# A change to a kernel

A Trainium2 kernel in raw Bass. Each change is traced through the code before it is run; then its result is given, and at the end why.

## The inputs

From the reference program:

~~~python
D_MODEL = 1024
BATCH = 1
SEQ = 1024
DEPTH = 1
DEC_BATCH = 8
DEC_SEQ = 4
PAST_LEN = 1024
PAGE_SIZE = 128
HEAD_DIM = 64
NSA_HEADS = 8
NSA_GROUPS = 2
NSA_HPG = NSA_HEADS // NSA_GROUPS
RET_HEADS = 4
RET_DK = 64
RET_DV = 64
MEM_HEADS = 4
N_MEM = 256
CMP_BLK = 32
CMP_STRIDE = 16
CMP_HID = 256
SLC_BLK = 64
N_SEL = 16
WINDOW = 512
Q_BLK = 128
RET_CHUNK = 128
N_EXPERTS = 32
TOP_K = 4
D_FF = 1024
SWIGLU_LIMIT = 7.0
SWIGLU_ALPHA = 1.702
MOE_BLK = 128
EPS = 1e-6
NEG = -1e30
BIG = 1e9
ROPE_BASE = 10000.0
SLC_RATIO = SLC_BLK // CMP_STRIDE
CMP_OVL = CMP_BLK // CMP_STRIDE - 1
NSA_Q_COLS = NSA_HEADS * HEAD_DIM
NSA_KV_COLS = 2 * NSA_GROUPS * HEAD_DIM
NSA_GATE_COLS = 3 * NSA_HEADS
RET_QK_COLS = RET_HEADS * RET_DK
RET_V_COLS = RET_HEADS * RET_DV
MEM_Q_COLS = MEM_HEADS * HEAD_DIM
SPLIT_SIZES = (NSA_Q_COLS, NSA_KV_COLS, NSA_KV_COLS, NSA_KV_COLS, NSA_GATE_COLS,
               RET_QK_COLS, RET_QK_COLS, RET_V_COLS, RET_V_COLS, MEM_Q_COLS)
~~~

The reference program's inputs, by name, type and shape:

~~~text
x_prompt: float32 [1, 1024, 1024]
x_sample: float32 [8, 4, 1024]
mem_prompt: float32 [1, 256, 1024]
cache_cmp_kv: float32 [1, 80, 128, 2, 2, 64]
cache_slc_kv: float32 [1, 80, 128, 2, 2, 64]
cache_win_kv: float32 [1, 8, 512, 2, 2, 64]
state_ret: float32 [1, 8, 4, 64, 64]
cache_mem_kv: float32 [1, 8, 256, 2, 4, 64]
page_table: int32 [8, 8]
norm1_g: float32 [1, 1024]
w_in: float32 [1, 1024, 2584]
q_norm_g: float32 [1, 64]
k_norm_cmp_g: float32 [1, 64]
k_norm_slc_g: float32 [1, 64]
k_norm_win_g: float32 [1, 64]
cmp_pe_k: float32 [1, 32, 64]
cmp_w1_k: float32 [1, 2048, 256]
cmp_w2_k: float32 [1, 256, 64]
cmp_pe_v: float32 [1, 32, 64]
cmp_w1_v: float32 [1, 2048, 256]
cmp_w2_v: float32 [1, 256, 64]
ret_norm_g: float32 [1, 64]
mem_norm_g: float32 [1, 1024]
w_mem_kv: float32 [1, 1024, 512]
mem_q_norm_g: float32 [1, 64]
mem_k_norm_g: float32 [1, 64]
w_out: float32 [1, 1024, 1024]
norm2_g: float32 [1, 1024]
w_router: float32 [1, 1024, 32]
b_router: float32 [1, 32]
w_up: float32 [1, 32, 1024, 2048]
b_up: float32 [1, 32, 2048]
w_down: float32 [1, 32, 1024, 1024]
b_down: float32 [1, 32, 1024]
~~~

## The kernel

This version passes the check below. Parts that the changes do not touch are left out, as marked.

~~~python
import concourse.bass as bass
from concourse import mybir
from contextlib import ExitStack
ALU = mybir.AluOpType
ACT = mybir.ActivationFunctionType
AX = mybir.AxisListType
F32 = mybir.dt.float32
BF16 = mybir.dt.bfloat16
I32 = mybir.dt.int32
P = 128
D = 1024
KC = D // P
S = 1024
PT = S // P
DB, QS = 8, 4
SR = DB * QS
T = S + SR
NT = PT + 1
HD = 64
G, HPG = 2, 4
NMEM = 256
MT = NMEM // P
IN = 2584
# ... lines 24 to 26 left out
NCMP = 63
HID = 256
PAGES, PAGE = 8, 128
POOL_PAGES = (1, 4, 7)
ACT_PAGES = (2, 5)
WIN = 512
NE, TOPK, FF = 32, 4, 1024
# ... lines 34 to 46 left out
def shape_tables():
# ... lines 48 to 79 left out
    for pair in range(2):
# ... lines 81 to 87 left out
    ds = np.zeros((P, 4, SR))
# ... lines 89 to 94 left out
    for half in range(2):
# ... lines 96 to 112 left out
    at, packed = {}, []
# ... lines 114 to 117 left out
    for names in (early, late + tuple(n for n in tab if n not in early + late)):
        cols, off = [], 0
# ... lines 120 to 123 left out
        packed.append(np.ascontiguousarray(np.concatenate(cols, 1)))
# ... lines 125 to 132 left out
    pass
def rows(t):
    return SR if t == PT else P
# ... lines 136 to 149 stand in the diff
    for jt in range(4):
        eng.dma_start(rows_of[:, jt].rearrange("p a (r d) -> p r a d", r=2)[:, r], prompt[:, jt, r]).then_inc(semaphore[0], 16)
def phase_project(nc, k):
    i, o, at, C = k.i, k.o, k.at, k.C
# ... lines 154 to 158 left out
    pg = lambda t: 4 * min(t, NT) + max(t - NT, 0)
    with ExitStack() as ctx:
        sb = lambda n, s, d=F32: ctx.enter_context(nc.sbuf_tensor(n, s, d))
        ps = lambda n, s, d=F32: ctx.enter_context(nc.psum_tensor(n, s, d))
        sem = k.sem
# ... lines 164 to 173 left out
        sTm = k.buT[:].rearrange("p (h n) -> p h n", h=4)
# ... lines 175 to 180 left out
        xT = [ps(f"xTp{j}", [P, 4, P]) for j in range(2)]
# ... lines 182 to 188 left out
        s_x = sem("x_loaded")
# ... lines 190 to 197 left out
        s_out = [sem(f"z_stored{j}") for j in range(2)]
        s_dc, s_g0 = sem("project_dve_chain"), sem("gains_ready")
        s_gr, s_gt = sem("gain_rows_loaded"), sem("gain_rows_turned")
# ... lines 201 to 210 left out
        def _(sp):
            def load_x(t):
                if t >= 1:
                    sp.wait_ge(s_xs, t)
                sp.dma_start(xb[:rows(t), :], xsrc(t)).then_inc(s_x, 16)
# ... lines 216 to 224 left out
            with nc.allow_non_contiguous_dma(reason="gain vectors, small"):
                sp.dma_start(gx[:, 1, :], i["mem_norm_g"].rearrange("l (c p) -> p (l c)", p=P)).then_inc(s_c, 16)
                for j, n in enumerate(("q_norm_g", "mem_q_norm_g")):
                    for half in range(2):
                        sp.dma_start(gq[64 * half:64 * half + 64, j:j + 1], i[n].rearrange("l d -> d l")).then_inc(s_c, 16)
            load_w(2)
            sp.dma_start(C[:, P:], i["tables_a"][:, P:]).then_inc(s_c, 16)
            for j, n in enumerate(("k_norm_slc_g", "k_norm_win_g", "mem_k_norm_g")):
                sp.dma_start(ghead[:, j, :], i[n].broadcast_to([P, HD])).then_inc(s_c, 16)
            sp.dma_start(k.tok[:], i["tokens"]).then_inc(s_c, 16)
            sp.dma_start(k.pages[:], i["page_table"].rearrange("(o b) p -> o (b p)", o=1)).then_inc(s_c, 16)
            for n in range(3, len(SL)):
                load_w(n)
            for t in range(NA):
                if t == 2:
                    with nc.allow_non_contiguous_dma(reason="position encodings and gain, small"):
                        for j, n in enumerate(("k", "v")):
                            sp.dma_start(k.pe_c[:, j, :], i[f"cmp_pe_{n}"][0].rearrange("(c r) d -> (r d) c", r=2)).then_inc(k.s_enc, 16)
                        for half in range(2):
                            sp.dma_start(k.gkc[64 * half:64 * half + 64, :], i["k_norm_cmp_g"].rearrange("l d -> d l")).then_inc(k.s_enc, 16)
# ... lines 245 to 249 left out
                if t == PT:
                    for j in range(2):
                        sp.wait_ge(s_out[j], stored(PT - 2 + j))
# ... lines 253 to 266 left out
                elif t == PT:
# ... lines 268 to 271 left out
                else:
                    if t == NT:
                        sp.wait_ge(s_o, PT)
                        sp.wait_ge(s_pt, pg(PT) + 4)
                        wk = i["cmp_w1_k"][0].rearrange("(c p) h -> p c h", p=P)
                        sp.dma_start(k.buT[:].rearrange("p (c h) -> p c h", h=HID), wk[:, 13:15]).then_inc(k.s_key_w, 16)
                        sp.dma_start(k.bdT[:].rearrange("p (c h) -> p c h", h=HID), wk[:, 15:16]).then_inc(k.s_key_w, 16)
# ... lines 279 to 285 stand in the diff
            for t in range(NA):
                R, zz = rows(t), z[t % 2]
# ... lines 288 to 297 left out
                if t == PT:
                    for j in range(2):
                        pool.wait_ge(s_out[j], stored(PT - 2 + j))
# ... lines 301 to 307 stand in the diff
            def pre(t):
                R = rows(t)
# ... lines 310 to 312 left out
                for c in range(KC):
                    mm = nc.tensor.transpose(xT[c // 4][:, c % 4, :R], xs[:R, c * P:(c + 1) * P], ident[:R, :R])
                mm.then_inc(s_xT, 1)
            def project(t):
                R = rows(t)
                pe.wait_ge(s_xnT, 2 * t + (2 if t else 1))
                for n, (c0, cn) in enumerate(slices(t)):
# ... lines 320 to 387 left out
            def retention_scores(t):
                pe.wait_ge(s_ptev, pg(t) + 4)
# ... lines 390 to 418 left out
            nc.tensor.transpose(oR[:, 0:KC], gain_rows, ident[:KC, :KC]).then_inc(s_gt, 1)
# ... lines 420 to 429 left out
        def _(act):
            def pre(t):
                R = rows(t)
                act.wait_ge(s_x, 16 * (t + 1))
# ... lines 434 to 438 left out
            def evict_z(t):
# ... lines 440 to 444 left out
                for n, (c0, cn) in enumerate(slices(t)):
                    s = zs(t) + n
                    act.wait_ge(s_zmm, s + 1)
                    if n == 0 and t >= 2:
                        act.wait_ge(s_out[t % 2], stored(t - 2))
# ... lines 450 to 452 left out
                        else:
                            act.wait_ge(s_pt, pg(t - 1))
                            act.wait_ge(s_rot, min(t - 1, NT))
                    nc.scalar.copy(zz[:R, c0:c0 + cn], zp[s % 2][:R, :cn]).then_inc(s_zev, 1)
# ... lines 457 to 463 left out
            def evict_sample():
# ... lines 465 to 468 left out
                act.wait_ge(s_out[t % 2], stored(t - 2))
                act.wait_ge(s_pool, t - 1)
                act.wait_ge(s_o, t - 1)
                for n in range(4):
                    nc.scalar.copy(zz[:SR, 512 * n:512 * n + 512], zp[0][32 * n:32 * n + 32, :]).then_inc(s_zev, 1)
# ... lines 474 to 480 left out
            def squares(t):
# ... lines 482 to 485 left out
                elif t >= 1:
                    act.wait_ge(s_pt, pg(t - 1) + (2 if t - 1 < NT else 1))
# ... lines 488 to 496 left out
            def evict_post(t, step):
# ... lines 498 to 500 left out
                if step == 2:
                    act.wait_ge(s_pt, g + 1)
                    if t >= NT:
                        nc.scalar.copy(k.mkT[:, :, (t - NT) * P:(t - NT + 1) * P], pt[g % 2][:, 0:2, :]).then_inc(s_ptev, 1)
# ... lines 505 to 511 left out
                if step == 3 and t < NT:
                    act.wait_ge(s_pt, g + 3)
                    nc.scalar.copy(k.rT[:, 0:4, :R], pt[g % 2][:, :, :R]).then_inc(s_ptev, 1)
                    act.wait_ge(s_pt, g + 4)
                    nc.scalar.copy(k.rT[:, 4:6, :R], pt[(g + 1) % 2][:, 0:2, :R]).then_inc(s_ptev, 1)
# ... lines 517 to 530 left out
        def _(dve):
            n_dc = [0]
            def link(ins):
                n_dc[0] += 1
                ins.then_inc(s_dc, 1)
                dve.wait_ge(s_dc, n_dc[0])
# ... lines 537 to 551 left out
            def norm(t):
# ... lines 553 to 556 left out
                nc.vector.tensor_scalar(hss[:R, 0, :], hss[:R, 0, :], 1.0 / HD, EPS, ALU.mult, ALU.add).then_inc(s_hms, 1)
# ... lines 558 to 578 left out
                if t >= 1:
                    dve.wait_ge(s_pt, pg(t))
# ... lines 581 to 594 left out
            def retention(t):
                dve.wait_ge(s_sT, t + 1)
                nc.vector.tensor_tensor(sTm, sTp[:], C[:, at["dmaskT"]].rearrange("p (h n) -> p h n", h=4), ALU.mult).then_inc(s_sTm, 1)
# ... lines 598 to 609 left out
            dve.wait_ge(s_gt, 1)
# ... lines 611 to 613 left out
            for t in range(NA):
                if t == 1:
                    dve.wait_ge(s_c, 16 * 11)
                    nc.vector.tensor_scalar(gq[:], gq[:], HD ** -0.5, None, ALU.mult).then_inc(s_g0, 1)
# ... lines 618 to 628 left out
def phase_compress(nc, k):
    i, o, at, C, B = k.i, k.o, k.at, k.C, k.B
    SEQ = [("T", 0, 0), ("T", 0, 1), ("M", 0, 0, 0), ("M", 0, 0, 1), ("M", 0, 1, 0), ("M", 0, 1, 1),
           ("M", 1, 0, 0), ("M", 1, 0, 1), ("S", 0, 0), ("S", 0, 1), ("M", 1, 1, 0), ("N", 0, 0), ("M", 1, 1, 1), ("S", 1, 0),
           ("M", 2, 0, 0), ("N", 1, 0), ("M", 2, 0, 1), ("S", 1, 1), ("M", 2, 1, 0), ("S", 2, 0), ("M", 2, 1, 1), ("N", 2, 0), ("S", 2, 1)]
    with ExitStack() as ctx:
# ... lines 635 to 659 stand in the diff
        raw, sq, rt = sb("kc_raw", [P, 252]), sb("kc_sq", [P, 252]), sb("kc_rt", [P, 252])
        tp = [ps(f"ctp{j}", [P, 4, P]) for j in range(3)]
        acc = [ps(f"cacc{j}", [P, 512]) for j in range(2)]
        ret_o = [t[:SR, 0, :].rearrange("p (i n) -> p i n", i=2) for t in tp[1:]]
        kcp, vcp, bp = ps("kcp", [P, 512]), ps("vcp", [P, 512]), ps("cbp", [P, 512])
        s_w = [k.s_key_w, sem("value_weights_loaded")]
        s_s, s_x, s_xo = sem("cmp_small_loaded"), k.s_pairs, k.s_pool_pairs
        s_xa = [None] + [sem(f"act_pairs_loaded{j}") for j in range(2)]
        s_t, s_te = sem("pairs_transposed"), [sem("pairs_evicted_dve"), sem("pairs_evicted_act")]
        s_b, s_be = sem("pe_bias_done"), sem("pe_bias_evicted")
        s_m, s_g = sem("hidden_done"), sem("gelu_done")
# ... lines 671 to 674 left out
        s_l, s_z, s_q, s_rs, s_rm, s_ro, s_rd = (sem("state_loaded"), sem("qxi_zeroed"), sem("qxi_spread"), sem("s_ret_scores"),
                                                 sem("s_ret_masked"), sem("s_ret_out"), sem("s_ret_delta"))
        s_sg, s_rms, s_rrt, s_st, s_out, s_gt = (sem("silu_sigmoid"), sem("ret_mean_square"), sem("ret_root"), sem("state_updated"),
                                           sem("state_stored"), sem("gates_ready_ret"))
# ... lines 679 to 695 stand in the diff
            sp.dma_start(B[:, 0:first_b], i["tables_b"][:, 0:first_b]).then_inc(s_tb, 16)
            for done, value in k.z_stored:
                sp.wait_ge(done, value)
# ... lines 699 to 719 stand in the diff
            for e in range(2):
                act.dma_start(k.value_w[e], wv[:, e:12:2]).then_inc(s_w[1], 16)
            for op, gi, kv, *half in SEQ:
                nb = SRC[gi][1]
                if op == "T":
                    act.wait_ge(s_t, 2 * kv + 2)
                    nc.scalar.copy(by_phase(xT[kv][:, 1, :]), in_order(tp[(2 * kv + 1) % 3])).then_inc(s_te[1], 1)
                if (op, gi, kv) == ("T", 0, 1):
                    for done, value in k.z_stored:
                        act.wait_ge(done, value)
# ... lines 730 to 751 stand in the diff
                    nc.scalar.activation(sq[:, :nn], raw[:, :nn], ACT.Square).then_inc(s_sq, 1)
                    act.wait_ge(s_ms, gi + 1)
                    nc.scalar.activation(rt[:, :nn], rt[:, :nn], ACT.Sqrt).then_inc(s_rt, 1)
# ... lines 755 to 759 left out
        def _(pe):
            ident = C[:, at["ident"]]
            def retention():
# ... lines 763 to 778 left out
                mm.then_inc(s_rd, 1)
# ... lines 780 to 784 left out
            for op, gi, kv, *half in SEQ:
                b0, nb = SRC[gi]
                if op == "T":
                    if kv == 0:
                        pe.wait_ge(s_x[0], 64)
                        pe.wait_ge(s_xo[0], 64)
# ... lines 791 to 798 left out
                if op == "M" and gi == 0:
                    hh = half[0]
# ... lines 801 to 813 left out
                    if n >= 2:
                        pe.wait_ge(s_g, n - 1)
                    for jj in range(16):
                        c0 = 64 * (jj % 8) + jj // 8
                        mm = nc.tensor.matmul(acc[n % 2][:, :126].rearrange("p (g n) -> p g n", n=NCMP),
                                              w1[kv][jj][:, hh * P:hh * P + P], xT[kv][:, :, c0:c0 + NCMP], start=(jj == 0), stop=(jj == 15))
                    mm.then_inc(s_m, 1)
                    if hh == 0:
# ... lines 822 to 826 left out
                    if kv == 1 and hh == 1:
                        retention()
# ... lines 829 to 859 stand in the diff
                            pe.wait_ge(s_kc, gi)
                        for g in range(G):
                            for hh in range(2):
                                mm = nc.tensor.matmul(kcp[64 * g:64 * g + 64, :nb * NCMP].rearrange("p (b n) -> p b n", n=NCMP),
                                                      w2[:, 0, hh, :], h4(hh)[:, g], start=(hh == 0), stop=(hh == 1))
                        mm.then_inc(s_k, 1)
                    else:
                        if gi >= 1:
                            pe.wait_ge(s_vc, gi)
                        for b in range(nb):
                            for g in range(G):
                                for hh in range(2):
# ... lines 872 to 881 left out
        def _(dve):
            n_dc = [0]
            def link(ins):
                n_dc[0] += 1
                ins.then_inc(s_dc, 1)
                dve.wait_ge(s_dc, n_dc[0])
            parts = ((P, slice(0, PT), 0, 4 * PT), (SR, slice(PT, NT), 4 * PT, 4 * NT))
            def sample_operands():
# ... lines 890 to 895 left out
                for h in range(4):
                    last = nc.vector.tensor_tensor(vz[:, h], k.rvs[:, h * 64:h * 64 + 64].unsqueeze(1).broadcast_to([SR, DB, HD]),
                                                   bc(B[:SR, at["ofrow"]], HD), ALU.mult)
                last.then_inc(s_q, 1)
                dve.wait_ge(s_rs, 1)
                dm = B[:SR, at["dmaskTs"]].rearrange("p (i a n) -> p a i n", a=2, i=2)
                so = sTm[:].rearrange("p (i a) n -> p a i n", a=2)
                nc.vector.tensor_tensor(so[:, 0], ret_s[0][:], dm[:, 0], ALU.mult)
                nc.vector.tensor_tensor(so[:, 1], ret_s[1][:], dm[:, 1], ALU.mult).then_inc(s_rm, 1)
# ... lines 905 to 920 stand in the diff
                    last = nc.vector.tensor_copy(k.oret[:SR, PT, :].rearrange("p (i a e) -> p a i e", i=2, a=2)[:, a], ret_o[a][:])
                last.then_inc(s_rc, 1)
                dve.wait_ge(s_rd, 1)
                for m in range(2):
                    f = st[:, m].rearrange("p b e -> p (b e)")
                    last = nc.vector.scalar_tensor_tensor(out=f, in0=f, scalar=C[:, at["decay"]][:, 2 + m:3 + m], in1=ret_d[m][:],
                                                          op0=ALU.mult, op1=ALU.add)
                last.then_inc(s_st, 1)
            def mean_squares():
                for R, ts, a, b in parts:
# ... lines 931 to 933 left out
                    nc.vector.tensor_scalar(ms[:R, a:b], ms[:R, a:b], 1.0 / HD, EPS, ALU.mult, ALU.add).then_inc(s_rms, 1)
            def gates():
                dve.wait_ge(s_sg, 2)
                dve.wait_ge(s_gn, 16)
                for R, ts, a, b in parts:
                    hv = lambda x: x[:R, ts].rearrange("p t (h d) -> p (t h) d", d=64)
                    link(nc.vector.tensor_tensor(k.rg[:R, ts], k.rg[:R, ts], silu[:R, ts], ALU.mult))
                    last = nc.vector.tensor_tensor(hv(k.rg), hv(k.rg), gain[:R].unsqueeze(1).broadcast_to([R, b - a, HD]), ALU.mult)
                last.then_inc(s_gt, 1)
            def normalise():
                dve.wait_ge(s_rrt, 1)
                for R, ts, a, b in parts:
                    hv = lambda x: x[:R, ts].rearrange("p t (h d) -> p (t h) d", d=64)
                    link(nc.vector.reciprocal(ms[:R, a:b], ms[:R, a:b]))
                    link(nc.vector.tensor_tensor(hv(k.oret), hv(k.oret), bc(ms[:R, a:b], HD), ALU.mult))
                    link(nc.vector.tensor_tensor(k.oret[:R, ts], k.oret[:R, ts], k.rg[:R, ts], ALU.mult))
            nc.vector.memset(share[:], 1.0 / 32)
            for op, gi, kv, *half in SEQ:
                b0, nb = SRC[gi]
                nn = nb * NCMP
                if (op, gi, kv) == ("S", 0, 1):
                    mean_squares()
                if (op, gi, kv, half) == ("M", 2, 0, [1]):
# ... lines 957 to 964 stand in the diff
                    dve.wait_ge(s_b, 2 * kv + 2)
                    nc.vector.tensor_copy(bias[:, 2 * kv:2 * kv + 2], bp[:, HID * kv:HID * kv + 2]).then_inc(s_be, 1)
# ... lines 967 to 972 stand in the diff
                    dve.wait_ge(s_k, gi + 1)
                    nc.vector.tensor_copy(raw[:, :nn], kcp[:, :nn]).then_inc(s_raw, 1)
                if op == "S" and kv == 1:
                    dve.wait_ge(s_v, gi + 1)
                    nc.vector.tensor_copy(k.vc[:, b0:b0 + nb, :], vcp[:NCMP, :nb * P].rearrange("p (b x) -> p b x", b=nb)).then_inc(s_vc, 1)
                if op == "N":
# ... lines 979 to 982 left out
                    nc.vector.scalar_tensor_tensor(out=k.kcT[:, b0:b0 + nb, :].rearrange("p b n -> p (b n)"), in0=raw[:, :nn], scalar=gkc[:, 0:1],
                                                   in1=rt[:, :nn], op0=ALU.mult, op1=ALU.mult).then_inc(s_kc, 1)
def phase_prompt(nc, k):
    i, o, at, C, B = k.i, k.o, k.at, k.C, k.B
    wide = lambda x: UNITS[x][1] >= 4 and UNITS[x][0] in ("L", "W")
    win = lambda qt: list(range(max(0, qt - 4), qt + 1))
    UNITS = []
# ... lines 990 to 1021 left out
    with ExitStack() as ctx:
        sb = lambda n, s, d=F32: ctx.enter_context(nc.sbuf_tensor(n, s, d))
        ps = lambda n, s, d=F32: ctx.enter_context(nc.psum_tensor(n, s, d))
        sem = k.sem
# ... lines 1026 to 1038 left out
        s_m, s_sg = sem("masks_ready"), sem("gates_ready")
# ... lines 1040 to 1043 left out
        s_dc, s_out, s_z = sem("prompt_dve_chain"), sem("ret_state_stored"), sem("zero_ready")
# ... lines 1045 to 1050 left out
        def _(sp):
            for h in range(4):
                own = slice(64 * (h % 2), 64 * (h % 2) + 64)
                sp.dma_start(o["ret_p"][0, 0, h], k.Rbd[h // 2][own, own]).then_inc(s_out, 16)
            sp.dma_start(k.slot_dram.rearrange("e (r s) w -> (e r) (s w)", r=4), i["empty_slots"].rearrange("e (r s) w -> (e r) (s w)", r=4)).then_inc(s_out, 16)
            sp.wait_ge(s_z, 1)
            for rows_dram in (k.acc_dram, k.h_dram):
                sp.dma_start(rows_dram[T:T + PAD, :].rearrange("(b p) d -> p b d", p=PAD // 2),
                             zero[:PAD // 2].unsqueeze(1).broadcast_to([PAD // 2, 2, D])).then_inc(s_out, 16)
            load_caches(sp, k, False)
            sp.dma_start(o["win_s"].rearrange("l b s k g d -> (l b) s (k g d)")[:, :WIN - QS, :],
                         i["cache_win_kv"].rearrange("l b s k g d -> (l b) s (k g d)")[:, QS:, :]).then_inc(s_out, 16)
            sp.wait_ge(s_out, 16 * 7 + 16)
            sp.wait_ge(s_t, last_step[("M", PT - 1, 0)] + 1)
# ... lines 1065 to 1074 left out
        def _(pe):
            ident = C[:, at["ident"]]
            def scores(x):
# ... lines 1078 to 1094 left out
                else:
                    kT, first = (k.ksT, 0) if kind == "L" else (k.kwT, win(qt)[0])
# ... lines 1097 to 1242 left out
        def _(dve):
            n_dc = [0]
            def link(ins):
                n_dc[0] += 1
                ins.then_inc(s_dc, 1)
                dve.wait_ge(s_dc, n_dc[0])
# ... lines 1249 to 1328 left out
            for x in range(len(AT)):
                first = x < len(UNITS) and not wide(x) and not (x and wide(x - 1))
# ... lines 1331 to 1344 left out
def load_caches(eng, k, pool):
    for b in range(DB // 2):
        for pg in range(PAGES):
# ... lines 1348 to 1350 left out
            page = eng.value_load(k.pages[0:1, n:n + 1], min_val=0, max_val=k.i["cache_slc_kv"].shape[1] - 1)
# ... lines 1352 to 1367 left out
def phase_sample(nc, k):
    i, o, at, C, B = k.i, k.o, k.at, k.C, k.B
# ... lines 1370 to 1374 left out
    with ExitStack() as ctx:
        sb = lambda n, s, d=F32: ctx.enter_context(nc.sbuf_tensor(n, s, d))
        ps = lambda n, s, d=F32: ctx.enter_context(nc.psum_tensor(n, s, d))
        sem = k.sem
# ... lines 1379 to 1391 left out
        tp = [ps(f"stp{j}", [P, 4, P]) for j in range(3)]
# ... lines 1393 to 1403 left out
        def load_half(eng, c0, pages, loaded):
            for b in range(NB):
                for pg in pages:
                    n = (NB + b) * PAGES + pg
                    page = eng.value_load(k.pages[0:1, n:n + 1], min_val=0, max_val=i["cache_slc_kv"].shape[1] - 1)
# ... lines 1409 to 1640 left out
        def _(dve):
            n_dc = [0]
            def link(ins):
                n_dc[0] += 1
                ins.then_inc(s_dc, 1)
                dve.wait_ge(s_dc, n_dc[0])
# ... lines 1647 to 1673 left out
            def selected_maxima(st):
                nmk = B[:, at["newmask"]][:, st * SR:(st + 1) * SR]
                nc.vector.tensor_tensor(Pr[:, NS:WN], sN[:, 0:SR], nmk, ALU.add)
                for j in range(2):
# ... lines 1678 to 1687 left out
                    last = mx(nmh[:, j:j + 1], Pr[:, a:a + 512 + SR * j])
# ... lines 1689 to 1711 left out
            def mix(st):
                dve.wait_ge(s_ot, 1 if st == 0 else 3)
                for g in range(G):
# ... lines 1715 to 1717 left out
                    last = nc.vector.tensor_copy(dst, src)
# ... lines 1719 to 1747 left out
            for a in range(2):
                h = slice(64 * a, 64 * a + 64)
                for m in range(2):
                    for y in range(2):
                        c0 = (2 * y + m) * P
                        src = sW[h, c0:c0 + P].rearrange("p (x y h q) -> p x y h q", x=4, y=2, q=QS)[:, :, y, 2 * m + a]
                        last = nc.vector.tensor_copy(k.mixT[h, 6 + m, S:T].rearrange("p (x y q) -> p x y q", y=2, q=QS)[:, :, y], src)
# ... lines 1755 to 1765 left out
def phase_moe(nc, k):
    i, at, C, B = k.i, k.at, k.C, k.B
    with ExitStack() as ctx:
        sb = lambda n, s, d=F32: ctx.enter_context(nc.sbuf_tensor(n, s, d))
        ps = lambda n, s, d=F32: ctx.enter_context(nc.psum_tensor(n, s, d))
        sem = k.sem
# ... lines 1772 to 1788 left out
        hot, M = sb("onehot", [P, 2, TOPK, NE]), sb("chosen", [P, NT, NE])
        v8, i8, f8 = sb("top8", [P, 8]), sb("top8_at", [P, 8], mybir.dt.uint32), sb("top4_at", [P, TOPK])
        gd, gs = sb("gate_exp", [P, 2, TOPK]), sb("gate_sum", [P, 2])
        pair = sb("token_gate", [P, PT, TOPK, 2])
# ... lines 1793 to 1795 left out
        far, firstf, first = sb("first_far_behind", [P, NE]), sb("first_f", [P, 2]), sb("first_expert", [P, 1], I32)
# ... lines 1797 to 1814 left out
        ones_e, nb, inc, st, over, cap = (row(n) for n in range(6))
# ... lines 1816 to 1819 left out
        tp = [ps(f"etp{j}", [P, 4, P]) for j in range(2)]
# ... lines 1821 to 1824 left out
        s_w, s_g, s_x = k.s_w_out, sem("e_small_loaded"), k.s_x
# ... lines 1826 to 1831 left out
        s_m, s_rk, s_e, s_ge, s_d, s_sc = (sem("chosen_ready"), sem("ranks_done"), sem("gate_diff"), sem("gate_exp_done"),
# ... lines 1833 to 1840 left out
        s_i0, s_hs = sem("first_slots_loaded"), sem("sample_h_stored")
# ... lines 1842 to 1850 left out
        s_out, s_nat, s_fin = [sem(f"summed_loaded{t}") for t in range(NT)], sem("rows_in_order"), sem("outputs_stored")
# ... lines 1852 to 1858 left out
        half = lambda ap, n: ap.rearrange("p (b y x) -> p y b x", b=4, y=2)[:, n]
# ... lines 1860 to 1868 left out
        LAST = NE - 1
# ... lines 1870 to 1882 left out
        def need(eng, semaphore, value, absorb=False):
# ... lines 1884 to 1888 left out
        def overflow(eng, body, first=None, after=None):
# ... lines 1890 to 1912 left out
        def _(sp):
# ... lines 1914 to 1965 left out
            last = ordered_expert(sp, LAST)
# ... lines 1967 to 2135 left out
                nc.tensor.matmul(rk[:R, 0:NE], B[:, at["before"]][:, :R], M[:, t, :], start=False, stop=True).then_inc(s_rk, 1)
# ... lines 2137 to 2241 left out
        def _(act):
# ... lines 2243 to 2294 left out
            for j in range(TOPK):
                last = nc.scalar.activation(pair_s[SR * j:SR * j + SR, 1:2], gd[:SR, PT % 2, j:j + 1], ACT.Copy,
# ... lines 2297 to 2345 left out
        def _(dve):
# ... lines 2347 to 2349 left out
            def link(ins):
                n_dc[0] += 1
                ins.then_inc(s_dc, 1)
                dve.wait_ge(s_dc, n_dc[0])
# ... lines 2354 to 2377 left out
            def choose(t):
                R = rows(t)
                L = k.logits[:R, t % 2, :]
# ... lines 2381 to 2395 left out
            def destinations(t):
# ... lines 2397 to 2405 left out
                else:
                    with nc.allow_low_precision(reason="whole numbers, summed in float32"):
                        for j in range(TOPK):
                            last = V.tensor_reduce(dest_s[SR * j:SR * j + SR], hd[:SR, j, :], AX.X, ALU.add)
# ... lines 2410 to 2494 left out
            def prepare(n, e):
                if n >= 4:
                    dve.wait_ge(s_acc, 16 * added(n - 3))
                V.tensor_copy(idx_n[:, n % 4], idx[:, bass.ds(e * 8, 8)]).then_inc(s_ix, 1)
                V.tensor_copy(bu_n[:, n % 4], k.buT[:, bass.ds(e * 16, 16)]).then_inc(s_bu, 1)
# ... lines 2500 to 2569 left out
            def rows_in_order(loaded, which=ORDER):
                for t in which:
                    R = rows(t)
                    dve.wait_ge(s_out[t], loaded)
# ... lines 2574 to 2580 left out
            V.tensor_copy(bu_n[:, 0], k.buT[:, bass.ds(e0 * 16, 16)]).then_inc(s_bu, 1)
# ... lines 2582 to 2605 left out
            def block_body(b):
# ... lines 2607 to 2611 left out
                V.tensor_copy(bu_o[:], k.buT[:, bass.ds(e * 16, 16)]).then_inc(s_bu, 1)
# ... lines 2613 to 2618 left out
def program(nc, i, o, at):
    k = Ctx()
    k.i, k.o = i, o
    with ExitStack() as ctx:
        taken = []
        def sem(name):
            taken.append(nc.alloc_semaphore(name))
            return taken[-1]
# ... lines 2627 to 2630 left out
        k.sem = sem
        k.at = {n: slice(a, a + w) for n, (a, w) in at.items()}
# ... lines 2633 to 2635 left out
        sb = lambda n, s, d=F32: ctx.enter_context(nc.sbuf_tensor(n, s, d))
# ... lines 2637 to 2642 left out
        with ExitStack() as att:
# ... lines 2644 to 2657 left out
            k.pages = sb("pages", [1, DB * PAGES], I32)
            k.Rbd = [sb("ret_state0", [P, P])[:], shared[:, 8064:8192]]
            k.pe_c, k.gkc, k.s_enc = k.key[:].rearrange("p (j c) -> p j c", j=2), k.cnt[:, 0:1], sem("encodings_loaded")
            k.s_pairs = [sem(f"pairs_loaded{j}") for j in range(3)]
            k.s_pool_pairs = [sem(f"pool_pairs_loaded{j}") for j in range(3)]
            k.s_key_w, k.s_tables_b = sem("key_weights_loaded"), sem("tables_b_loaded")
            nB, nk, nv = i["tables_b"].shape[1], (DB + 1) * NCMP, (DB + 1) * P
            def kept(home):
                k.kept = home[:, 0:nB + nk + nv]
                k.B = home[:, 0:nB]
                k.kcT = home[:, nB:nB + nk].rearrange("p (b n) -> p b n", n=NCMP)
                k.vc = home[:NCMP, nB + nk:nB + nk + nv].rearrange("p (b x) -> p b x", x=P)
            with ExitStack() as early:
                k.w_in = early.enter_context(nc.sbuf_tensor("w_in", [P, KC, IN], F32))
# ... lines 2672 to 2679 stand in the diff
                phase_project(nc, k)
                phase_compress(nc, k)
            sb("kept_part_of_w_in", [P, nB + nk + nv])
            k.mixT = sb("mixT", [P, KC, T])
            recycle()
            with ExitStack() as dec:
                k.nat = dec.enter_context(nc.sbuf_tensor("cache_rows", [P, DB // 2, PAGES, 256], F32))
                k.natw = dec.enter_context(nc.sbuf_tensor("window_rows", [P, DB // 2, 4, 256], F32))
                k.s_cache, k.s_cache_pool = sem("caches_loaded"), sem("pool_caches_loaded")
                k.s_keys, k.s_vals = [sem(f"keys_loaded{b}") for b in range(DB // 2)], sem("values_loaded")
                k.s_keys_pool, k.s_vals_pool = [sem(f"pool_keys_loaded{b}") for b in range(DB // 2)], sem("pool_values_loaded")
# ... lines 2691 to 2698 left out
                k.s_x = [sem(f"xr_loaded{j}") for j in range(2)]
# ... lines 2700 to 2710 left out
_OUTS = [("xp", (1, S, D)), ("xs", (DB, QS, D)), ("cmp_p", (1, 1, S, 2, G, HD)), ("slc_p", (1, 1, S, 2, G, HD)),
         ("win_p", (1, 1, WIN, 2, G, HD)), ("ret_p", (1, 1, 4, HD, HD)), ("mem_p", (1, 1, NMEM, 2, 4, HD)),
         ("cmp_s", (1, DB, QS, 2, G, HD)), ("slc_s", (1, DB, QS, 2, G, HD)), ("win_s", (1, DB, WIN, 2, G, HD)),
         ("ret_s", (1, DB, 4, HD, HD))]
def kernel(**inputs):
    import numpy as _np
    import concourse.bacc as _bacc
    from concourse import mybir as _mybir
    from concourse.bass_utils import run_bass_kernel_spmd as _run
    nc = _bacc.Bacc("TRN2", target_bir_lowering=False, num_devices=1)
# ... lines 2721 to 2728 stand in the diff
    for n, a in given.items():
        arrays[f"in_{n}"] = a
# ... lines 2731 to 2736 left out
~~~

## The check

Each version is built for the chip and then run in the instruction-level simulator with its race detector on. The run must end, and the outputs must be finite and agree with the reference within bounds. A version can fail by a data race, a semaphore race, a deadlock, NaN or inf, wrong values, a read of memory that it has not written, or a refusal by the build. The simulator fills memory that was never written with NaN and refuses most reads of bytes that still belong to an earlier tile. The race detector takes semaphore waits and drains, with what follows from them, as order. Queue order serves between TensorE's matmuls and transposes, except in the row-tile case below; on another engine it does not order a compute instruction's write after an earlier compute instruction's read, whatever the distance. It also counts as data races, when nothing orders them, two engines on one PSUM bank and 32-partition quadrant, reads included; two matmuls from different row tiles of one tiling mode into one bank and quadrant; and two Pool instructions in which different Q7 cores both read or both write the same 16 partitions, the cores being counted from each operand's start partition. A wait on an engine's compute instruction covers its earlier compute instructions. Most reads of SBUF or PSUM bytes last written under another tensor's name are refused, padding included.

## Change 1, to the kernel above

~~~diff
--- before.py
+++ after.py
@@ -136,14 +136,16 @@
 def bc(ap, n):
     return ap.unsqueeze(2).broadcast_to([ap.shape[0], ap.shape[1], n])
 SRC = [(8, 1), (0, 4), (4, 4)]
+BOTH = slice(0, 2)
 SP_PAGES = [pg for pg in range(PAGES) if pg not in POOL_PAGES + ACT_PAGES]
-def load_pages(k, eng, gi, sequences, pages, semaphore):
+def load_pages(k, eng, gi, kv, sequences, pages, semaphore):
     for b in sequences:
         for pg in pages:
             n = (SRC[gi][0] + b) * PAGES + pg
             page = eng.value_load(k.pages[0:1, n:n + 1], min_val=0, max_val=k.i["cmp_pages"].shape[0] - 1)
-            src = k.i["cmp_pages"][bass.ds(page, 1)].rearrange("o p x -> (o p) x")
-            eng.dma_start(k.page_home[gi][b][:, pg], src).then_inc(semaphore[gi], 16)
+            src = k.i["cmp_pages"][bass.ds(page, 1)].rearrange("o p v x -> (o p) v x")
+            at = slice(128 * (PAGES * (b % 2) + pg), 128 * (PAGES * (b % 2) + pg) + 128)
+            eng.dma_start(k.page_home[:, kv, b // 2, at], src[:, kv]).then_inc(semaphore, 16)
 def load_prompt(k, eng, r, semaphore):
     prompt = k.o["cmp_p"].rearrange("l b (t m r) k g d -> (l b m) t r (k g) d", m=P, r=2)
     rows_of = k.hid.rearrange("p (t a x) -> p t a x", t=4, a=4)
@@ -279,7 +281,7 @@
                     sp.wait_ge(s_zev, zs(t + 1))
                     sp.dma_start(flat(o["mem_p"])[(t - NT) * P:(t - NT + 1) * P], zz[:, 0:512]).then_inc(so, 16)
                 if t >= PT:
-                    load_pages(k, sp, 1, ((0,), (), ())[t - PT], SP_PAGES, k.s_pairs)
+                    load_pages(k, sp, 1, BOTH, ((0,), (), ())[t - PT], SP_PAGES, k.s_pairs[1])
             k.z_stored = [(s_out[t % 2], stored(t)) for t in (NA - 2, NA - 1)]
         @block.gpsimd
         def _(pool):
@@ -301,7 +303,7 @@
                     pool.wait_ge(s_zmm, zs(NT))
                     load_prompt(k, pool, 1, k.s_pool_pairs)
                 if t >= PT:
-                    load_pages(k, pool, 1, ((0,), (), ())[t - PT], POOL_PAGES, k.s_pool_pairs)
+                    load_pages(k, pool, 1, BOTH, ((0,), (), ())[t - PT], POOL_PAGES, k.s_pool_pairs[1])
         @block.tensor
         def _(pe):
             ident = C[:, at["ident"]]
@@ -635,25 +637,26 @@
         sb = lambda n, s, d=F32: ctx.enter_context(nc.sbuf_tensor(n, s, d))
         ps = lambda n, s, d=F32: ctx.enter_context(nc.psum_tensor(n, s, d))
         sem = k.sem
-        second = sb("second_pages", [P, 4, 2048])
-        k.page_home[2] = [second[:, b].rearrange("p (q x) -> p q x", q=PAGES) for b in range(4)]
-        free = second[:].rearrange("p b x -> p (b x)")
-        xT = [free[:, 1024 * j:1024 * j + 1024].rearrange("p (g n) -> p g n", g=G) for j in range(2)]
+        second = sb("differences_sums", [P, 8192])
+        at_free = lambda off, n: second[:, off:off + n]
+        xT = [at_free(4096 + 1024 * j, 1024).rearrange("p (g n) -> p g n", g=G) for j in range(2)]
+        pairs_of = k.page_home.rearrange("p v s (q r e x) -> p v s q r e x", q=16, r=8, e=2)
+        after = [at_free(2048 * kv, 2048).rearrange("p (s q r x) -> p s q r x", s=2, q=16, r=8) for kv in range(2)]
+        wsum = [at_free(off, 2048).rearrange("p (r h) -> p r h", r=8) for off in (6144, 4096)]
+        middle = [sb(f"middle{j}", [P, 256]) for j in range(2)]
         rest_w = sb("weight_rest", [P, 4, HID])
         w1 = [[k.key_w[0][:, jj] for jj in range(8)] + [k.key_w[1][:, jj] for jj in range(5)] + [k.buT[:, 0:HID], k.buT[:, HID:2 * HID], k.bdT[:]],
               [k.value_w[jj % 2][:, jj // 2] for jj in range(12)] + [rest_w[:, jj] for jj in range(4)]]
         w2 = sb("w2", [P, 2, 2, HD])
         pe_c, gkc = k.pe_c, k.gkc
         bias = sb("cbias", [P, 4])
-        hid = k.hid[:, 0:2 * 2 * 504].rearrange("p (a b n) -> p a b n", a=2, b=2)
+        hid = k.hid.rearrange("p (a b n) -> p a b n", a=2, b=2)
         pairs = k.hid.rearrange("p (t a x) -> p t a x", t=4, a=4)
-        at_free = lambda off, n: free[:, off:off + n]
-        silu = at_free(2048, NT * 256).rearrange("p (t x) -> p t x", t=NT)
-        qx = at_free(4352, 512).rearrange("p (i b n) -> p i b n", i=2, b=DB)
-        sTm = at_free(4864, 4 * SR)[:SR].rearrange("p (h n) -> p h n", h=4)
-        vz = at_free(4992, 2048)[:SR].rearrange("p (h b d) -> p h b d", h=4, b=DB)
-        st = at_free(7040, 1024).rearrange("p (i b d) -> p i b d", i=2, b=DB)
-        columns = [ap.rearrange("p b (q v g r n) -> p v r b g q n", q=PAGES, v=2, g=G, r=8) for ap in (k.first_pages, second[:])]
+        silu = at_free(0, NT * 256).rearrange("p (t x) -> p t x", t=NT)
+        qx = at_free(2304, 512).rearrange("p (i b n) -> p i b n", i=2, b=DB)
+        sTm = at_free(2816, 4 * SR)[:SR].rearrange("p (h n) -> p h n", h=4)
+        st = at_free(2944, 1024).rearrange("p (i b d) -> p i b d", i=2, b=DB)
+        vz = at_free(6144, 2048)[:SR].rearrange("p (h b d) -> p h b d", h=4, b=DB)
         sq_r, ms, gain = sb("ret_sq", [P, 256]), sb("ret_ms", [P, NT * 4]), sb("ret_gain", [P, HD])
         share = sb("one_32nd", [P, 1])
         dram_state = lambda ap: ap[0].rearrange("b (i a) d e -> (a d) i b e", a=2)
@@ -679,17 +682,20 @@
         ret_d = [kcp, vcp]
         ret_s = [t[:SR, 0:2 * SR].rearrange("p (i n) -> p i n", i=2) for t in ret_d]
         s_bp, s_rc, s_tb, s_gn = sem("pe_bias_parts_copied"), sem("s_ret_out_copied"), sem("sample_tables_loaded"), sem("ret_gain_loaded")
-        s_h1, s_hc, s_hs = sem("first_half_done"), sem("first_half_copied"), sem("halves_summed")
+        s_mid, s_mc, s_hs = sem("middle_done"), sem("middle_copied"), sem("outputs_summed")
+        s_df, s_ws = sem("differences_ready"), sem("weight_sums_ready")
+        s_xv, s_xov, s_xav = sem("value_pages_loaded"), sem("pool_value_pages_loaded"), sem("act_value_pages_loaded")
         pass_of = {x[1:]: n for n, x in enumerate(x for x in SEQ if x[0] == "M")}
-        halves = [acc, tp[1:]]
+        outer = [(acc[n][:, 256:512], third[:].rearrange("p a b -> p (a b)")[:, 0:256]) for n, third in enumerate((tp[0], tp[2]))]
+        mid = [acc[n][:, 0:256] for n in range(2)]
         by_phase = lambda ap: ap.rearrange("p (r n) -> p n r", r=8)
         in_order = lambda t: t[:].rearrange("p a b -> p (a b)").rearrange("p (n r) -> p n r", r=8)
         done_by = lambda n, e: (n + 1 - e) // 2
         block = ctx.enter_context(nc.Block())
-        def second_home_free(eng):
-            eng.wait_ge(s_m, 4)
-            eng.wait_ge(s_gt, 1)
-            eng.wait_ge(s_out, 32)
+        def load_second(eng, pages, semaphores):
+            for kv in range(2):
+                eng.wait_ge(s_m, pass_of[1, kv, 1] + 1)
+                load_pages(k, eng, 2, kv, range(4), pages, semaphores[kv])
         @block.sync
         def _(sp):
             first_b = at["dmaskTs"].stop
@@ -699,21 +705,20 @@
             sp.dma_start(gain[:], i["ret_norm_g"].broadcast_to([P, HD])).then_inc(s_gn, 16)
             for m in range(2):
                 sp.dma_start(st[:, m], dram_state(i["state_ret"])[:, m]).then_inc(s_l, 16)
-            load_pages(k, sp, 1, (1, 2, 3), SP_PAGES, s_x)
+            load_pages(k, sp, 1, BOTH, (1, 2, 3), SP_PAGES, s_x[1])
             sp.dma_start(B[:, first_b:], i["tables_b"][:, first_b:]).then_inc(k.s_tables_b, 16)
             for j, n in enumerate(("k", "v")):
                 sp.dma_start(w2[:, j], i[f"cmp_w2_{n}"][0].rearrange("(c p) d -> p c d", p=P)).then_inc(s_s, 16)
             sp.wait_ge(s_st, 1)
             for m in range(2):
                 sp.dma_start(dram_state(o["ret_s"])[:, m], st[:, m]).then_inc(s_out, 16)
-            second_home_free(sp)
-            load_pages(k, sp, 2, range(4), SP_PAGES, s_x)
+            load_second(sp, SP_PAGES, (s_x[2], s_xv))
+            sp.wait_ge(s_out, 32)
         @block.gpsimd
         def _(pool):
             nc.gpsimd.memset(qx[:], 0.0).then_inc(s_z, 1)
-            load_pages(k, pool, 1, (1, 2, 3), POOL_PAGES, s_xo)
-            second_home_free(pool)
-            load_pages(k, pool, 2, range(4), POOL_PAGES, s_xo)
+            load_pages(k, pool, 1, BOTH, (1, 2, 3), POOL_PAGES, s_xo[1])
+            load_second(pool, POOL_PAGES, (s_xo[2], s_xov))
         @block.scalar
         def _(act):
             wv = i["cmp_w1_v"][0].rearrange("(c p) h -> p c h", p=P)
@@ -730,22 +735,26 @@
                     act.dma_start(rest_w[:], wv[:, 12:16]).then_inc(s_w[1], 16)
                     for R, ts in ((P, slice(0, PT)), (SR, slice(PT, NT))):
                         nc.scalar.activation(silu[:R, ts], k.rg[:R, ts], ACT.Sigmoid).then_inc(s_sg, 1)
-                    load_pages(k, act, 1, range(4), ACT_PAGES, s_xa)
+                    load_pages(k, act, 1, BOTH, range(4), ACT_PAGES, s_xa[1])
                 if op == "M":
                     hh = half[0]
                     n = pass_of[gi, kv, hh]
-                    out = hid[:, kv, hh, :nb * 126]
+                    out = hid[:, kv, hh, :126 if gi == 0 else 512]
                     if gi == 0:
                         act.wait_ge(s_be, kv + 1)
                         act.wait_ge(s_m, n + 1)
-                        src = acc[n % 2][:, :nb * 126]
+                        src = acc[n % 2][:, :126]
                     else:
+                        act.wait_ge(s_mid, n - 3)
+                        if n >= 6:
+                            act.wait_ge(s_hs, n - 5)
+                        nc.scalar.copy(middle[n % 2][:], mid[n % 2]).then_inc(s_mc, 1)
                         act.wait_ge(s_hs, n - 3)
                         src = out
                     nc.scalar.activation(out, src, ACT.Gelu_apprx_tanh, bias=bias[:, 2 * kv + hh:2 * kv + hh + 1]).then_inc(s_g, 1)
-                    if (gi, kv, hh) == (0, 1, 1):
-                        second_home_free(act)
-                        load_pages(k, act, 2, range(4), ACT_PAGES, s_xa)
+                    if gi == 1 and hh == 1:
+                        act.wait_ge(s_m, n + 1)
+                        load_pages(k, act, 2, kv, range(4), ACT_PAGES, (s_xa[2], s_xav)[kv])
                 if op == "N":
                     nn = nb * NCMP
                     act.wait_ge(s_raw, gi + 1)
@@ -829,31 +838,38 @@
                 if op == "M" and gi:
                     hh = half[0]
                     n = pass_of[gi, kv, hh]
-                    if kv == 0 and hh == 0:
-                        pe.wait_ge(s_x[gi], 16 * nb * len(SP_PAGES))
-                        pe.wait_ge(s_xo[gi], 16 * nb * len(POOL_PAGES))
-                        pe.wait_ge(s_xa[gi], 16 * nb * len(ACT_PAGES))
                     if n == 4:
-                        pe.wait_ge(s_g, 4)
+                        pe.wait_ge(s_g, n - 1)
                     elif n == 5:
                         pe.wait_ge(s_rc, 1)
                     else:
                         pe.wait_ge(s_hs, n - 5)
-                    for jj in range(16):
-                        out = halves[n % 2][jj // 8]
-                        out = out[:].rearrange("p a b -> p (a b)") if n % 2 else out[:]
-                        out = out.rearrange("p (b g q n) -> p g b q n", b=nb, g=G, q=PAGES)
-                        for g in range(G):
-                            mm = nc.tensor.matmul(out[:, g], w1[kv][jj][:, hh * P:hh * P + P], columns[gi - 1][:, kv, jj % 8, :, g],
-                                                  start=jj % 8 == 0 and g == 0, stop=jj % 8 == 7 and g == G - 1)
-                        if jj == 7:
-                            mm.then_inc(s_h1, 1)
+                    if hh == 0:
+                        pe.wait_ge(s_df, 2 * gi + kv - 1)
+                    def products(out, weights, columns):
+                        for r in range(8):
+                            mm = nc.tensor.matmul(out.rearrange("p (s q x) -> p s q x", s=2, q=16), weights[r], columns[:, :, :, r],
+                                                  start=r == 0, stop=r == 7)
+                        return mm
+                    def middle_products():
+                        if gi == 1 and hh == 0:
+                            pe.wait_ge(s_ws, kv + 1)
+                        products(mid[n % 2], [wsum[kv][:, r, hh * P:hh * P + P] for r in range(8)],
+                                 pairs_of[:, kv, :, :, :, 1]).then_inc(s_mid, 1)
+                    block_of = lambda first: [w1[kv][first + r][:, hh * P:hh * P + P] for r in range(8)]
+                    if n != 4:
+                        middle_products()
+                    products(outer[n % 2][0], block_of(0), pairs_of[:, kv, :, :, :, 0])
+                    mm = products(outer[n % 2][1], block_of(8), after[kv])
                     mm.then_inc(s_m, 1)
+                    if n == 4:
+                        middle_products()
                 if op == "S":
                     pe.wait_ge(s_g, pass_of[gi, kv, 1] + 1)
                     if gi == 0 and kv == 0:
                         pe.wait_ge(s_s, 16 * 2)
-                    h4 = lambda hh: hid[:, kv, hh, :nb * 126].rearrange("p (b g n) -> p g b n", g=G, n=NCMP)
+                    h4 = lambda hh: (hid[:, kv, hh, :126].rearrange("p (b g n) -> p g b n", g=G, n=NCMP) if gi == 0 else
+                                     hid[:, kv, hh, :].rearrange("p (b n g) -> p g b n", g=G, n=64)[:, :, :, 0:NCMP])
                     if kv == 0:
                         pe.wait_ge(s_st, 1)
                         if gi >= 1:
@@ -905,16 +921,44 @@
             def turned(kv):
                 dve.wait_ge(s_t, 2 * kv + 1)
                 nc.vector.tensor_copy(by_phase(xT[kv][:, 0, :]), in_order(tp[(2 * kv) % 3])).then_inc(s_te[0], 1)
-            def sum_of_halves(gi, kv, hh):
+            def differences(gi, kv):
+                if gi == 1 and kv == 1:
+                    dve.wait_ge(s_out, 32)
+                if gi == 1 and kv == 0:
+                    dve.wait_ge(s_x[1], 64 * len(SP_PAGES))
+                    dve.wait_ge(s_xo[1], 64 * len(POOL_PAGES))
+                    dve.wait_ge(s_xa[1], 64 * len(ACT_PAGES))
+                if gi == 2:
+                    dve.wait_ge((s_x[2], s_xv)[kv], 64 * len(SP_PAGES))
+                    dve.wait_ge((s_xo[2], s_xov)[kv], 64 * len(POOL_PAGES))
+                    dve.wait_ge((s_xa[2], s_xav)[kv], 64 * len(ACT_PAGES))
+                    dve.wait_ge(s_m, pass_of[1, kv, 1] + 1)
+                for s in range(2):
+                    even, odd, nxt = pairs_of[:, kv, s, :, :, 0], pairs_of[:, kv, s, :, :, 1], after[kv][:, s]
+                    if gi == 1:
+                        nc.vector.memset(nxt[:, 15, :, 6:8], 0.0)
+                    nc.vector.tensor_tensor(nxt[:, :, :, 0:6], even[:, :, :, 2:8], odd[:, :, :, 0:6], ALU.subtract)
+                    last = nc.vector.tensor_tensor(nxt[:, 0:15, :, 6:8], even[:, 1:16, :, 0:2], odd[:, 0:15, :, 6:8], ALU.subtract)
+                link(last)
+                for s in range(2):
+                    even, odd = pairs_of[:, kv, s, :, :, 0], pairs_of[:, kv, s, :, :, 1]
+                    last = nc.vector.tensor_tensor(even, even, odd, ALU.subtract)
+                last.then_inc(s_df, 1)
+            def weight_sums(kv):
+                if kv == 0:
+                    dve.wait_ge(s_rd, 1)
+                for r in range(8):
+                    last = nc.vector.tensor_tensor(wsum[kv][:, r], w1[kv][r], w1[kv][8 + r], ALU.add)
+                last.then_inc(s_ws, 1)
+            def outputs(gi, kv, hh):
                 n = pass_of[gi, kv, hh]
-                first, next_ = ((t[:].rearrange("p a b -> p (a b)") if n % 2 else t[:]).rearrange("p (x n) -> p x n", n=64) for t in halves[n % 2])
-                out = hid[:, kv, hh, :].rearrange("p (x n) -> p x n", n=NCMP)
+                out = hid[:, kv, hh, :].rearrange("p (x e g) -> p x e g", e=2, g=G)
+                pair = lambda ap: ap.rearrange("p (x g) -> p x g", g=G)
                 dve.wait_ge((s_k, s_v)[kv], gi)
-                dve.wait_ge(s_h1, n - 3)
-                nc.vector.tensor_copy(out, first[:, :, 0:NCMP]).then_inc(s_hc, 1)
+                dve.wait_ge(s_mc, n - 3)
                 dve.wait_ge(s_m, n + 1)
-                dve.wait_ge(s_hc, n - 3)
-                nc.vector.tensor_tensor(out, next_[:, :, 1:64], out, ALU.add).then_inc(s_hs, 1)
+                nc.vector.tensor_tensor(out[:, :, 0], pair(outer[n % 2][0]), pair(middle[n % 2][:]), ALU.add)
+                nc.vector.tensor_tensor(out[:, :, 1], pair(outer[n % 2][1]), pair(middle[n % 2][:]), ALU.add).then_inc(s_hs, 1)
             def sample_state():
                 dve.wait_ge(s_ro, 1)
                 for a in range(2):
@@ -957,8 +1001,17 @@
                     normalise()
                 if op == "T":
                     turned(kv)
+                if (op, gi, kv, half) == ("M", 1, 0, [0]):
+                    weight_sums(0)
+                    weight_sums(1)
                 if op == "M" and gi:
-                    sum_of_halves(gi, kv, half[0])
+                    outputs(gi, kv, half[0])
+                if (op, gi, kv, half) == ("M", 1, 0, [1]):
+                    differences(1, 1)
+                if (op, gi, kv, half) == ("M", 1, 1, [1]):
+                    differences(2, 0)
+                if (op, gi, kv, half) == ("M", 2, 0, [1]):
+                    differences(2, 1)
                 if op == "M" and gi == 0 and half[0] == 0:
                     dve.wait_ge(s_b, 2 * kv + 1)
                     nc.vector.tensor_copy(sq_r[:], bp[:, HID * kv:HID * kv + HID]).then_inc(s_bp, 1)
@@ -967,6 +1020,8 @@
                     if kv == 0:
                         sample_operands()
                         gates()
+                    else:
+                        differences(1, 0)
                 if (op, gi, kv, half) == ("M", 0, 1, [1]):
                     sample_state()
                 if op == "S" and kv == 0:
@@ -2672,8 +2727,7 @@
                 strip = lambda c: k.w_in[:, c, 512:2560]
                 by_row = lambda ap: ap.rearrange("p (c h) -> p c h", h=HID)
                 k.hid = strip(2)
-                k.first_pages = k.w_in[:, 3:7, 512:2560]
-                k.page_home = [None, [strip(3 + b).rearrange("p (q x) -> p q x", q=PAGES) for b in range(4)], None]
+                k.page_home = k.w_in[:, 3:7, 512:2560].rearrange("p (v s) x -> p v s x", v=2)
                 k.key_w = [by_row(strip(7)), by_row(k.w_in[:, 1, 1280:2560])]
                 k.value_w = [k.w_in[:, 2:8, 256 * e:256 * e + 256] for e in range(2)]
                 kept(k.w_in[:].rearrange("p c n -> p (c n)"))
@@ -2721,8 +2775,8 @@
     (tables_a, tables_b), at, tokens, slots = shape_tables()
     arrays, i, o = {}, {}, {}
     given = {n: _np.ascontiguousarray(inputs[n]) for n in _INS}
-    rows = given.pop("cache_cmp_kv")[0].reshape(-1, 8, 8, 2, 2, G, HD)
-    given["cmp_pages"] = _np.ascontiguousarray(rows.transpose(0, 3, 6, 4, 5, 2, 1)).reshape(-1, P, 256)
+    rows = given.pop("cache_cmp_kv")[0].reshape(-1, 4, 2, 8, 2, 2, G, HD)
+    given["cmp_pages"] = _np.ascontiguousarray(rows.transpose(0, 4, 7, 5, 3, 2, 1, 6)).reshape(-1, P, 2, P)
     given["tables_a"], given["tables_b"] = tables_a, tables_b
     given["tokens"] = tokens
     given["empty_slots"] = slots
~~~

### Trace

1. Hunks in order.
   - `load_pages` gains `kv`. It writes `page_home[:, kv, b // 2, at]` and increments a single semaphore.
   - The calls in project pass `BOTH`.
   - The compress buffers become `second` [P, 8192], carved into `after`, `wsum`, `xT`, `silu`, `qx`, `sTm`, `st` and `vz`, plus `middle` of two [P, 256].
   - New semaphores are `s_mid`, `s_mc`, `s_hs`, `s_df`, `s_ws`, `s_xv`, `s_xov` and `s_xav`.
   - The PSUM views are `mid[n] = acc[n][:, 0:256]` and `outer[n] = (acc[n][:, 256:512], tp[0] or tp[2])`.
   - `load_second` replaces `second_home_free`.
   - ACT copies `mid` to `middle`. PE runs three groups of eight matmuls per pass. DVE runs `differences`, `weight_sums` and `outputs`.
   - `h4` is re-indexed, and the host packs the pages in a new order.

2. Is the algebra right? With chunks c, the even output is W0·c(2m) + W1·c(2m+1) and the odd output is W0·c(2m+1) + W1·c(2m+2). The middle is (W0+W1)·c(2m+1). `even - odd` times W0 plus the middle gives the first. `nxt = even_next - odd` times W1 plus the middle gives the second. Both agree.

3. Do the page columns match? The host transpose `(0, 4, 7, 5, 3, 2, 1, 6)` gives page, (parity, d), v, then (r, e, m, g), where x = (m, g) has 8 entries. Taking `even[..., 2:8]` against `odd[..., 0:6]` moves m by one. `6:8` takes columns 0:2 of the next q, with q = 8(b%2)+page. At q = 15 the memset supplies zero. At q = 7 the neighbour is another sequence, which reaches only n = 63, and `[:, :, :, 0:NCMP]` drops that. `out` is (x, e, g) with x = 128, hence 512 columns, or four sequences of 64 times G. This agrees with `h4`.

4. Space inside `second`: `after` takes 0:4096, `xT` 4096:6144, `wsum[1]` 4096:6144 and `wsum[0]` 6144:8192. `silu` takes 0:2304, `qx` 2304:2816, `sTm` 2816:2944, `st` 2944:3968 and `vz` 6144:8192. All of it fits. `differences(1, 0)` overwrites `silu`, which `gates` read under `link(...)`, so those reads are waited for. `differences(1, 1)` overwrites `st` after `s_out` reaches 32. `wsum` follows `s_rd`, and PE issued the M(0,1,1) matmuls that read `xT` before the retention matmuls.

5. Counts for the pages: SP_PAGES has 3 pages (0, 3, 6), and four sequences give 16·12 = 192 = `64 * 3`. POOL_PAGES agrees at 192, and ACT_PAGES at 64·2 = 128. For group 2 the key and value halves go to separate semaphores, each loaded after `s_m` reaches `pass_of[1, kv, 1] + 1`. By then the PE reads of those columns are over, including the middle group, which for n = 5 and n = 7 is issued before the outer ones.

6. Can the new waits close a cycle? At n = 4 PE needs `s_g` 3, `s_df` 1 and, for the middle, `s_ws` 1. DVE produces `s_df` 1 in the `else: differences(1, 0)` branch and `s_ws` at M(1,0,0), after `s_rd` from the earlier retention. `outputs` for n = 4 needs `s_k` 1, from S(0,0) on PE, which comes after n = 5. Pass n = 5 needs only `s_rc`, so PE gets there. At n = 6 it needs `s_hs` 1 and `s_df` 2, both given once `s_k` 1 is met. No cycle shows.

7. Now the PSUM banks. `acc` is `[P, 512]` float32, 2 KiB per partition, which is one whole bank. So `mid[n % 2]` (columns 0:256) and `outer[n % 2][0]` (columns 256:512) lie in the same bank, on all four quadrants.

8. What separates ACT's read of the one from PE's write of the other? At n = 5, PE waits `s_rc` 1. It then runs `middle_products()`, whose last matmul does `.then_inc(s_mid, 1)`, bringing `s_mid` to 2. With no wait in between, it issues `products(outer[1][0], ...)`, eight matmuls into `acc[1][:, 256:512]`. ACT does `act.wait_ge(s_mid, n - 3)`, which is 2, and then `nc.scalar.copy(middle[1][:], mid[1])`, reading `acc[1][:, 0:256]`. The copy waits for nothing from the outer group: `s_m` is waited on only after the gelu, and `s_hs` n-3 comes after the copy. In the other direction PE waits on no `s_mc`. The two are therefore unordered, an ACT read against a PE write on one bank and the same quadrants. The Trainium skill's page on PSUM says disjoint columns of one bank and quadrant still collide.

9. Does n = 4 escape? There the middle group is issued last, after both outer groups, so `s_mid` 1 covers the writes to `acc[0]`. The next write to `acc[0]`, at n = 6, waits `s_hs` 1, which follows `s_mc`. That pass is clean.

10. A middle and a last trip: n = 6 waits `s_hs` 1 on both PE and ACT, then PE issues middle before outer on `acc[0]`, and ACT's copy after `s_mid` 3 is again loose against the eight outer matmuls. At n = 11, in `acc[1]`, the order is the same: `s_mid` 8 frees the copy while the outer group is being written. Every pass from 5 to 11 has the overlap.

11. A second place: n = 4 now waits `s_g` n - 1 = 3, which covers gelus 0 to 2 and so frees `acc[0]`. For n = 5, `acc[1]` was last read by gelu n = 3, which makes `s_g` 4. The printed wait at n = 5 is `s_rc` 1, a DVE copy after `s_ro`, and S(0,1) with its `s_g` 4 comes later in SEQ. No printed wait covers that gelu. Lines of `retention` are left out, so this one is only suspected.

12. Accumulation bits: `start=r == 0` of the outer group clears the whole bank's bits, but the middle group is already complete (or, at n = 4, the outer one is). The Trainium skill's PSUM page says the data stays, so no values are lost there.

13. Operand rules: each `tensor_tensor` in `outputs` takes one PSUM input and one SBUF input, `differences` uses SBUF only with equal start partitions, and matmul outputs are 256 columns inside one bank. None of this gives a refusal.

14. Weighing: build and waits appear sound and the arithmetic agrees. The ACT copy of `mid` beside PE's write of `outer[0]` in the same bank has no order from n = 5 on, and timing brings them together because PE continues at once. The forecast is a data race by PSUM bank conflict, first met at n = 5.

Verdict before the run: it fails with a data race (chance of passing: 4 in 100).

### Result

The version failed with a data race.

~~~text
PsumBankConflict: PSUM bank conflict (core 0): PE WRITE(cacc1) and the earlier Activation READ(cacc1) both use PSUM bank 4, partitions 0-31, and nothing orders them: the earlier instruction is Activation instruction #208 and engine PE is only synchronized with Activation instructions through #207.
Prior Instruction I-3238 : ACT Activation wait:S[hidden_done]>=4 out=[dt.float32@w_in_set+7216:[[20672, 128], [1, 126]]] in=[dt.float32@cacc1_set:[[512, 128], [1, 126]], dt.float32@cbias_set+3:[[4, 128], [1, 1]], 1, 0] func=ActivationFunctionType.Gelu_apprx_tanh  update:S[gelu_done]++1
Current Instruction I-3746 :  PE Matmult wait:S[s_ret_out_copied]>=1 out=[dt.float32@cacc1_set:[[512, 128], [1, 256]]] in=[dt.float32@w_in_set+8272:[[20672, 128], [2584, 2], [128, 16], [1, 8]], dt.float32@differences_sums_set+6272:[[8192, 128], [1, 128]]] start_tensor_calc=True stop_tensor_calc=False tile_size=(128, 128) tile_position=(0, 0) 
~~~

## Trying a fix

Step 11 found this: Activation #208 (I-3238) is gelu n = 3 reading `cacc1`; PE's I-3746 opens n = 5 with `s_rc` 1, synchronized only through #207. PE needs `s_g` 4. Step 8's loose copy of `mid` is mended too: ACT must wait `s_m` n + 1.

~~~diff
--- before.py
+++ after.py
@@ -747,4 +747,5 @@
                     else:
                         act.wait_ge(s_mid, n - 3)
+                        act.wait_ge(s_m, n + 1)
                         if n >= 6:
                             act.wait_ge(s_hs, n - 5)
@@ -842,4 +843,5 @@
                         pe.wait_ge(s_g, n - 1)
                     elif n == 5:
+                        pe.wait_ge(s_g, n - 1)
                         pe.wait_ge(s_rc, 1)
                     else:
~~~

`s_g` 4 orders gelu n = 3 before PE writes `acc[1]`, and that gelu needs only work before n = 5. With `s_m` n + 1 beside `s_mid`, ACT's copy follows all three groups of its pass; reuse of the bank two passes later waits for `s_hs`. PE reaches each `s_m` without that pass's copy, so no cycle shows. The remaining risk is a fault elsewhere in the buffers reused inside `second`, or in left-out lines. Chance of passing: 80 in 100.

The patched version passed the check.

The run confirms that `s_g` 4 at n = 5, with the copy's `s_m` n + 1, closes every race that the check finds; the patched version was not run on a chip. The patch cures the fault, and the change stays whole. It gives up the overlap of ACT's `middle` copy with the outer matmuls from n = 6 on. At n = 4 the new `s_m` 5 is redundant, since `s_mid` 1 comes later. At n = 5 the new `s_m` 6 is redundant too, so step 8's copy was not loose in that pass: before it, ACT's gelu n = 4 waits for `s_hs` 1, which DVE gives only after `s_k` 1, and PE issues S(0,0), which gives `s_k` 1, after all the matmuls of n = 5. The second wait mends the copies of n = 6 to 11. No run tried either wait alone, so the need for the second rests on the printed lines. For the copy alone, exchanging the places of `mid` and `outer[n % 2][1]`, so that `mid` has `tp[0]` or `tp[2]` to itself, is another place to mend; `s_g` 4 at n = 5 would still be needed.

## Why change 1 failed

Before the change, `s_g` 4 at n = 4 covered the gelu reads of both `acc` banks, and n = 5 wrote `tp[1:]`, so `s_rc` was enough there. The change put n = 5 into `acc[1]` and cut the earlier wait to 3.

The rule, in the stated check and the skill's PSUM page, is that two engines may not use one bank and quadrant unordered. If the two overlap on a chip, that page gives the error `PSUM_COLLISION` and mostly wrong data for the reader; that overlap is not run.

The trace in hindsight. The outcome was right, but the cause ranked first was not the pair reported. Step 11 found the reported one and left it "only suspected", because lines of `retention` are left out. The message settles that doubt.

Step 14's "first met at n = 5" holds for the pass but not for the pair it names: the message names the first middle matmul of n = 5 against the gelu. Its "waits appear sound" does not hold at n = 5. Steps 8, 10 and 14 are false where they call the copy of n = 5 unordered: they miss that gelu n = 4, earlier on ACT, waits for `s_hs` 1, which follows `s_k` 1 and so every matmul of n = 5. From n = 6 to n = 11 the fault of step 10 is real by the printed waits, but no run reported it; the patched version orders those copies. Step 1 lists `s_hs` among the new semaphores, but the old code has an `s_hs` too, named `halves_summed`.

To carry over. When a change moves an accumulator to another PSUM bank and lowers a wait count, list the last reader of each bank on every engine and check that the new first writer's wait reaches that reader's increment.
